# A change to a kernel

A Trainium2 kernel in Tile. Each change is traced through the code before it is run; then its result is given, and at the end why.

## The inputs

From the reference program:

~~~python
D_MODEL = 1024
BATCH = 1
SEQ = 1024
DEPTH = 4
N_MIXERS = 4
EPS = 1e-6
CONV_WIDTH = 1024
CONV_K = 3
FOX_HEADS = 8
FOX_HEAD_DIM = 128
FOX_WIDTH = FOX_HEADS * FOX_HEAD_DIM
Q_BLOCK = 128
GDN_HEADS = 8
GDN_HEAD_DIM = 128
GDN_WIDTH = GDN_HEADS * GDN_HEAD_DIM
GDN_CONV_K = 4
GDN_CHUNK = 64
SWA_HEADS = 16
SWA_KV_HEADS = 4
SWA_GROUP = SWA_HEADS // SWA_KV_HEADS
SWA_HEAD_DIM = 64
SWA_WIDTH = SWA_HEADS * SWA_HEAD_DIM
SWA_KV_WIDTH = SWA_KV_HEADS * SWA_HEAD_DIM
WINDOW = 128
ROPE_THETA = 10000.0
N_CONV_LAYERS = (DEPTH + 3) // 4
N_FOX_LAYERS = (DEPTH + 2) // 4
N_GDN_LAYERS = (DEPTH + 1) // 4
N_SWA_LAYERS = DEPTH // 4
kernel_name = "hybrid_interleaved_mixers"
_drawn_inputs = setup_inputs
def setup_inputs(seed: int = 0) -> dict:
    key = jax.random.key(seed)
    ks = jax.random.split(key, 24)
    f32 = jnp.float32
    D = D_MODEL
    def lin(k, shape):
        return jax.random.normal(k, shape, f32) * (shape[-2] ** -0.5)
    x = jax.random.normal(ks[0], (BATCH, SEQ, D), f32)
    offset = jax.random.randint(ks[1], (BATCH, 1), 0, 1024, dtype=jnp.int32)
    positions = offset + jnp.arange(SEQ, dtype=jnp.int32)[None, :]
    norm_w = 1.0 + 0.1 * jax.random.normal(ks[2], (DEPTH, D), f32)
    final_norm_w = 1.0 + 0.1 * jax.random.normal(ks[3], (D,), f32)
    conv_w_in = lin(ks[4], (N_CONV_LAYERS, D, 4 * CONV_WIDTH))
    conv_w_conv = jax.random.normal(ks[5], (N_CONV_LAYERS, CONV_K, CONV_WIDTH), f32) * (CONV_K ** -0.5)
    conv_w_out = lin(ks[6], (N_CONV_LAYERS, CONV_WIDTH, D))
    fox_w_in = lin(ks[7], (N_FOX_LAYERS, D, 4 * FOX_WIDTH + FOX_HEADS))
    fox_b_f = jax.random.uniform(ks[8], (N_FOX_LAYERS, FOX_HEADS), f32, 1.0, 5.0)
    fox_w_out = lin(ks[9], (N_FOX_LAYERS, FOX_WIDTH, D))
    gdn_w_in = lin(ks[10], (N_GDN_LAYERS, D, 4 * GDN_WIDTH + 2 * GDN_HEADS))
    gdn_w_conv = jax.random.normal(ks[11], (N_GDN_LAYERS, GDN_CONV_K, 3 * GDN_WIDTH), f32) * (GDN_CONV_K ** -0.5)
    gdn_a_log = jnp.log(jax.random.uniform(ks[12], (N_GDN_LAYERS, GDN_HEADS), f32, 1.0, 16.0))
    dt = jnp.exp(jax.random.uniform(ks[13], (N_GDN_LAYERS, GDN_HEADS), f32, math.log(1e-3), math.log(1e-1)))
    gdn_dt_bias = dt + jnp.log(-jnp.expm1(-dt))
    gdn_norm_w = 1.0 + 0.1 * jax.random.normal(ks[14], (N_GDN_LAYERS, GDN_HEAD_DIM), f32)
    gdn_w_out = lin(ks[15], (N_GDN_LAYERS, GDN_WIDTH, D))
    swa_w_in = lin(ks[16], (N_SWA_LAYERS, D, 2 * SWA_WIDTH + 2 * SWA_KV_WIDTH))
    swa_sinks = 0.5 * jax.random.normal(ks[17], (N_SWA_LAYERS, SWA_HEADS), f32)
    swa_w_out = lin(ks[18], (N_SWA_LAYERS, SWA_WIDTH, D))
    return {"x": x, "positions": positions, "norm_w": norm_w, "final_norm_w": final_norm_w,
            "conv_w_in": conv_w_in, "conv_w_conv": conv_w_conv, "conv_w_out": conv_w_out,
            "fox_w_in": fox_w_in, "fox_b_f": fox_b_f, "fox_w_out": fox_w_out,
            "gdn_w_in": gdn_w_in, "gdn_w_conv": gdn_w_conv, "gdn_a_log": gdn_a_log, "gdn_dt_bias": gdn_dt_bias,
            "gdn_norm_w": gdn_norm_w, "gdn_w_out": gdn_w_out,
            "swa_w_in": swa_w_in, "swa_sinks": swa_sinks, "swa_w_out": swa_w_out}
def setup_inputs(seed=0):
    import zlib
    import numpy as np
    out = dict(_drawn_inputs(seed))
    spreads = {}
    factors = {'swa_sinks': 22.402}
    for name, (base, spread) in spreads.items():
        noise = np.random.default_rng([zlib.crc32(name.encode()), seed]).standard_normal(out[name].shape)
        drawn = base * np.exp(spread * noise) if base else spread * noise
        out[name] = __import__('jax').numpy.asarray(drawn.astype(out[name].dtype))
    for name, factor in factors.items():
        out[name] = (out[name] * factor).astype(out[name].dtype)
    return out
~~~

## The kernel

This version passes the check below. Parts that the changes do not touch are left out, as marked.

~~~python
import itertools
import math
from contextlib import ExitStack
import numpy as np
import concourse.bass as bass
import concourse.tile as tile
from concourse import bass_utils, mybir
from concourse.masks import make_identity
from concourse._compat import with_exitstack
F32 = mybir.dt.float32
F32R = mybir.dt.float32r
I32 = mybir.dt.int32
# ... lines 13 to 16 left out
DRAM = bass.MemoryType.DRAM
P = 128
D = 1024
S = 1024
NC_ = D // P
NH = 2
HT = S // NH
EPS = 1e-6
WB = 6
NB = 3
# ... lines 27 to 33 left out
class Core:
    def __init__(self, ctx, tc, a):
# ... lines 36 to 38 left out
        self.const = ec(tc.tile_pool(name="const", bufs=1))
        self.act = ec(tc.tile_pool(name="act", bufs=1))
        self.wp = ec(tc.tile_pool(name="wp", bufs=1))
        self.wk = ec(tc.tile_pool(name="wk", bufs=1))
        self.small = ec(tc.tile_pool(name="small", bufs=2))
        self.ps = ec(tc.tile_pool(name="ps", bufs=1, space=PSUM))
        self.dram = ec(tc.tile_pool(name="dram", bufs=1, space=DRAM))
# ... lines 46 to 49 left out
        self.ident = self.const.tile([P, P], F32, name="ident")
        make_identity(nc, self.ident)
        self.ones = self.const.tile([P, P], F32, name="ones")
# ... lines 53 to 55 left out
        nc.gpsimd.affine_select(out=self.cmask, in_=self.cmask, pattern=[[-1, P]], compare_op=ALU.is_ge,
                                fill=1e30, base=0, channel_multiplier=1)
        self.mhalf = self.const.tile([P, 8], F32, name="mhalf")
        nc.vector.memset(self.mhalf, -0.5)
    def params(self):
        nc, a = self.nc, self.a
        rows = [("norm_w", 4 * NC_), ("conv_w_conv", 3 * NC_), ("gdn_norm_w", 1), ("final_norm_w", NC_)]
# ... lines 63 to 65 left out
        for nm, r in rows:
            src = a[nm].flatten().rearrange("(r p) -> r p", p=P)
# ... lines 68 to 73 left out
    def param_columns(self, prow, taps):
        nc, nr = self.nc, prow.shape[0]
        self.par = self.const.tile([P, nr], F32, name="par")
# ... lines 77 to 82 left out
    def col(self, nm, i):
        j = self.pcol[nm] + i
        return self.par[:, j:j + 1]
    def psum(self, tag, bufs=None):
        n = {"pj": 3, "tr": 2}.get(tag, 1) if bufs is None else bufs
        return self.ps.tile([P, 512], F32, name="ps_" + tag, tag=tag, bufs=n)
    def load_w(self, src, cols=P, eng=None):
        return [self.load_wk(src[j * 512:(j + 1) * 512, :], cols, eng) for j in range(2)]
    def load_wk(self, src, cols, eng=None):
        return self.split_w(self.raw_wk(src, cols), cols, eng)
    def raw_wk(self, src, cols):
        raw = self.wp.tile([P, 4, P], F32, name="wraw", bufs=3)
        self.nc.sync.dma_start(out=raw[:, :, :cols], in_=src.rearrange("(c p) n -> p c n", p=P))
        return raw
    def split_w(self, raw, cols, eng=None):
        nc = self.nc
        hi = self.wp.tile([P, 4, P], F32R, name="whi", bufs=WB)
        lo = self.wp.tile([P, 4, P], F32R, name="wlo", bufs=WB)
        nc.scalar.copy(hi[:, :, :cols], raw[:, :, :cols])
        (eng or nc.gpsimd).tensor_tensor(lo[:, :, :cols], raw[:, :, :cols], hi[:, :, :cols].bitcast(F32), op=ALU.subtract)
        return hi, lo
    def proj(self, w, half, m=P):
        return finish(self.proj_steps(w, half, m))
    def proj_steps(self, w, half, m=P, ps=None, cs=range(NC_)):
        nc = self.nc
        ps = self.psum("pj") if ps is None else ps
        for c in cs:
            hi, lo = w[c // 4]
            hi, lo = hi[:, c % 4, :m], lo[:, c % 4, :m]
            xhi, xlo = self.hhi[c][half], self.hlo[c][half]
            nc.tensor.matmul(ps[:m, :], hi, xhi, start=(c == 0), stop=False)
            nc.tensor.matmul(ps[:m, :], hi, xlo, start=False, stop=False)
            nc.tensor.matmul(ps[:m, :], lo, xhi, start=False, stop=(c == NC_ - 1))
            yield 64
        return ps
    def tmp(self, name, bufs=1):
# ... lines 119 to 123 left out
        ps = yield from self.proj_steps(w, half)
        y = self.Y[c][half]
        nc.scalar.activation(y, ps, AF.Tanh, scale=0.5)
        nc.vector.scalar_tensor_tensor(y, y, 1.0, ps, op0=ALU.add, op1=ALU.mult)
# ... lines 128 to 158 left out
    def start(self, layer, wsrc, st):
        nc = self.nc
        x = self.a["x"]
        E = mybir.EngineType
        scratch = itertools.cycle(("t", "cs", "sz"))
        xb, raws = [], []
        for b in range(8):
            xb.append(st.tile([P, D], F32, name="xb", bufs=8))
# ... lines 167 to 176 left out
        def stats(half, b, qs, q):
            src = xb[half * 4 + b][:, qs]
# ... lines 179 to 184 left out
        def turn(half, b, c):
            pt = pts[half][c]
# ... lines 187 to 195 left out
        with self.tc.manual_schedule(engines={E.PE, E.Activation, E.DVE}):
            for half in range(NH):
                ssqs.append(self.small.tile([P, 4, 2], F32, name="ssq"))
# ... lines 199 to 242 left out
    def out_half(self, half, wload, nxt, last):
# ... lines 244 to 253 left out
        for fo in range(NC_):
# ... lines 255 to 273 left out
            if last and fo == 4:
                for b in range(4):
                    ots[b] = self.fin.tile([P, D], F32, name="ot", bufs=8)
                    pt = self.out_rows(half, b, 0)
# ... lines 278 to 282 left out
        st = self.psum("ov")
# ... lines 284 to 292 left out
        for q in range(2):
            for b in range(4):
# ... lines 295 to 297 left out
                src = pts[b] if q else o
# ... lines 299 to 303 left out
    def out_rows(self, half, b, q):
        pt = self.psum("tr") if b % 2 else self.psum("sc", 2)
# ... lines 306 to 308 left out
def layer_conv(k, out):
    nc = k.nc
    w_in = k.a["conv_w_in"][0]
    with k.tc.tile_pool(name="cv", bufs=2) as p:
        k.start(0, [w_in[:, j * 1024:j * 1024 + P] for j in (1, 2)], p)
        for f in range(NC_):
# ... lines 315 to 323 left out
            def one_c(h):
                ps = k.proj(w["c"], h)
                cs = p.tile([P, HT], F32, name="cs", bufs=2)
                nc.scalar.copy(cs, ps)
                return cs
            def one_v(h, cs):
                ps = k.proj(w["v"], h)
                ins = nc.vector.tensor_tensor(u[:, 2 + h * HT:2 + (h + 1) * HT], ps, cs, op=ALU.mult)
# ... lines 332 to 359 left out
            cs = [one_c(h) for h in range(2)]
            t = [one_v(h, cs[h]) for h in range(2)]
# ... lines 362 to 372 left out
def layer_fox(k, out):
    nc = k.nc
    w_in = k.a["fox_w_in"][0]
    sc = 1.0 / math.sqrt(128.0)
    wload = lambda j, hd: k.load_w(w_in[:, j * 1024 + hd * P:j * 1024 + (hd + 1) * P])
    with k.tc.tile_pool(name="fx", bufs=1) as p:
        def keys(w, h):
            ps = yield from k.proj_steps(w, h)
            hi = p.tile([P, HT], F32R, name="khi", bufs=3)
            lo = p.tile([P, HT], F32R, name="klo", bufs=3)
            nc.scalar.copy(hi, ps)
            nc.vector.tensor_tensor(lo, ps, hi.bitcast(F32), op=ALU.subtract)
            return hi, lo
        def queries(w, h):
            ps = yield from k.proj_steps(w, h)
# ... lines 388 to 390 left out
            nc.vector.scalar_tensor_tensor(lo, ps, -sc, hi.bitcast(F32), op0=ALU.mult, op1=ALU.subtract)
            return hi, lo
        def wvalues(hd):
            w = []
            c0 = 2048 + hd * P
            for j in range(4):
                rows = w_in[j * 256:(j + 1) * 256, :].rearrange("(c p) n -> p c n", p=P)
                if hd:
                    raw = k.wp.tile([P, 2, 256], F32, name="wraw", bufs=3)
                    hi = k.wp.tile([P, 2, 256], F32R, name="whi", bufs=WB)
                    lo = k.wp.tile([P, 2, 256], F32R, name="wlo", bufs=WB)
                else:
                    flat = lambda nm, dt, bufs: p.tile([P, 528], dt, name=nm, bufs=bufs).rearrange("p (c n) -> p c n", n=264)
                    raw = p.tile([P, S], F32, name="c_b" if j % 2 else "c_m", bufs=1)[:, :528].rearrange("p (c n) -> p c n", n=264)
                    hi = flat("phi" if j % 2 else "plo", F32R, 2)
                    lo = flat("lg", F32R, 5)
                    nc.sync.dma_start(out=raw[:, :, 256:264], in_=rows[:, :, 4096:4104])
                nc.sync.dma_start(out=raw[:, :, 0:256], in_=rows[:, :, c0:c0 + 256])
                nc.scalar.copy(hi, raw)
                nc.gpsimd.tensor_tensor(lo, raw, hi.bitcast(F32), op=ALU.subtract)
                w.append((hi, lo))
            return w
        def values(w, b, fl):
            n = 256 if fl is None else 264
            ps = k.psum("pj")[:, :n]
            tok = slice((b % 4) * P, (b % 4 + 1) * P)
# ... lines 417 to 425 left out
            nc.vector.scalar_tensor_tensor(lo, ps[:, 0:256], 0.5, hi.bitcast(F32), op0=ALU.mult, op1=ALU.subtract)
# ... lines 427 to 430 left out
        ks0 = [(yield from keys(wk_, 0))]
        qs0 = [(yield from queries(wq, 0))]
        cd = k.dram.tile([8, S], F32, name="cd")
        g64 = lambda nm: p.tile([P, 8, 8], F32, name=nm)
        fl, ab, pre = g64("fl"), g64("fab"), g64("fpre")
        bf = p.tile([P, 8], F32, name="bf")
        nc.sync.dma_start(out=bf, in_=k.a["fox_b_f"][0].partition_broadcast(P))
        tri = p.tile([P, P], F32, name="tri")
        nc.gpsimd.memset(tri, 1.0)
        nc.gpsimd.affine_select(out=tri, in_=tri, pattern=[[1, P]], compare_op=ALU.is_ge,
                                fill=0.0, base=0, channel_multiplier=-1)
        def gates():
            nc.vector.tensor_tensor(fl, fl, bf.unsqueeze(1).broadcast_to([P, 8, 8]), op=ALU.add)
            nc.vector.scalar_tensor_tensor(ab, fl, -1.0, fl, op0=ALU.mult, op1=ALU.max)
            nc.scalar.activation(ab, ab, AF.Exp, scale=-1.0)
            nc.scalar.activation(ab, ab, AF.Ln, bias=1.0)
            nc.vector.scalar_tensor_tensor(fl, fl, 0.0, ab, op0=ALU.min, op1=ALU.subtract)
            nc.vector.memset(pre[:, 0, :], 0.0)
            for b in range(1, 8):
                nc.vector.tensor_tensor(pre[:, b, :], pre[:, b - 1, :], fl[:, b - 1, :], op=ALU.add)
            flat = lambda t: t.rearrange("p b h -> p (b h)")
# ... lines 452 to 463 stand in the diff
                wv = wvalues(0)
                ks.append(finish(keys(wk_, 1)))
                qs.append(finish(queries(wq, 1)))
                vs = [values(wv, b, fl) for b in range(8)]
                gates()
            else:
                wk_, wq = wload(1, hd), wload(0, hd)
                ks = [finish(keys(wk_, h)) for h in range(NH)]
                qs = [finish(queries(wq, h)) for h in range(NH)]
            c_b = p.tile([P, S], F32, name="c_b", bufs=1)
            nc.sync.dma_start(out=c_b, in_=cd[hd:hd + 1, :].broadcast_to([P, S]))
            c_m = p.tile([P, 8, P], F32, name="c_m", bufs=1)
            nc.gpsimd.tensor_tensor(c_m, c_b.rearrange("p (b k) -> p b k", k=P),
                                    k.cmask.unsqueeze(1).broadcast_to([P, 8, P]), op=ALU.add)
            if hd and hd % 2 == 0:
                wv = wvalues(hd)
                vs = [values(wv, b, None) for b in range(8)]
            wz = wload(3, hd)
            for h in range(NH):
# ... lines 483 to 486 left out
            for j in range(4):
                pq = []
                for i in (2 * j, 2 * j + 1):
                    pq.append(fox_probs(k, p, i, qs, ks, c_b, c_m))
                ov = k.psum("ov")
                qw = 2 * P
                for kk in range(j + 1):
                    pt = k.psum("tr")
# ... lines 495 to 497 left out
                    for kb in (2 * kk, 2 * kk + 1):
                        off = at
                        for qi in range(2):
                            if kb > 2 * j + qi:
                                continue
                            src = pq[qi][kb // 4][:, (kb % 4) * P:(kb % 4 + 1) * P]
                            nc.tensor.transpose(pt[:, at:at + P], src, k.ident)
                            at += P
                        offs.append((kb, off, at - off))
                    hi = p.tile([P, 528], F32R, name="phi", bufs=2)
                    lo = p.tile([P, 528], F32R, name="plo", bufs=2)
                    nc.scalar.copy(hi[:, :at], pt[:, :at])
                    nc.vector.tensor_tensor(lo[:, :at], pt[:, :at], hi[:, :at].bitcast(F32), op=ALU.subtract)
                    for kb, off, w in offs:
                        vhi, vlo = vs[kb]
                        ksl = slice((hd % 2) * P, (hd % 2 + 1) * P)
# ... lines 514 to 521 left out
def fox_probs(k, p, i, qs, ks, c_b, c_m):
    nc = k.nc
    qhi, qlo = qs[i // 4]
    qsl = slice((i % 4) * P, (i % 4 + 1) * P)
    qhi, qlo = qhi[:, qsl], qlo[:, qsl]
    n = (i + 1) * P
    mx = k.small.tile([P, 4], F32, name="mx", bufs=6)
    su = k.small.tile([P, 4], F32, name="su", bufs=6)
# ... lines 530 to 532 left out
    for k0 in range(0, n, HT):
        w = min(HT, n - k0)
        khi, klo = ks[k0 // HT]
        ps = k.psum("sc", 2)
# ... lines 537 to 539 left out
        lg = p.tile([P, 528], F32, name="lg", bufs=5)
        diag = k0 + w == n
        wd = w - P if diag else w
        if wd:
            nc.vector.tensor_tensor_reduce(lg[:, :wd], ps[:, :wd], c_b[:, k0:k0 + wd], 1.0, m, ALU.add, ALU.min,
# ... lines 545 to 547 left out
        if diag:
            nc.vector.tensor_tensor_reduce(lg[:, wd:w], ps[:, wd:w], c_m[:, i, :], 1.0, m, ALU.add, ALU.min,
                                           mx[:, mi:mi + 1])
            m = mx[:, mi:mi + 1]
        out.append((lg, w))
    for t, (lg, w) in enumerate(out):
        nc.scalar.activation(lg[:, :w], lg[:, :w], AF.Exp, bias=m, scale=-1.0, accum_out=su[:, t:t + 1])
    if len(out) > 1:
        nc.vector.tensor_tensor(su[:, 0:1], su[:, 0:1], su[:, 1:2], op=ALU.add)
    nc.vector.reciprocal(su[:, 3:4], su[:, 0:1])
    for lg, w in out:
        nc.vector.tensor_scalar(lg[:, :w], lg[:, :w], su[:, 3:4], None, op0=ALU.mult)
# ... lines 560 to 582 left out
        nc.scalar.activation(s1, an, AF.Sin, scale=0.5)
        nc.vector.scalar_tensor_tensor(nn, an, -1.0, an, op0=ALU.mult, op1=ALU.max)
        nc.scalar.activation(nn, nn, AF.Sin, scale=-0.5, bias=hpi)
# ... lines 586 to 591 left out
def layer_swa(k, out):
    nc = k.nc
    w_in = k.a["swa_w_in"][0]
    with k.tc.tile_pool(name="sw", bufs=1) as p:
# ... lines 596 to 604 left out
        nc.gpsimd.affine_select(out=band[:, :P], in_=band[:, :P], pattern=[[1, P]], compare_op=ALU.is_gt,
                                fill=1e30, base=0, channel_multiplier=-1)
        nc.gpsimd.affine_select(out=band[:, P:], in_=band[:, P:], pattern=[[-1, P]], compare_op=ALU.is_ge,
                                fill=1e30, base=0, channel_multiplier=1)
# ... lines 609 to 639 left out
        def split_keys(m, h):
# ... lines 641 to 643 left out
            for u in range(2):
                src = slice(u * 64, u * 64 + 64)
# ... lines 646 to 650 left out
        def queries(w, g, h):
# ... lines 652 to 654 left out
            for u in range(2):
                q = p.tile([P, HT], F32R, name="qst", bufs=4)
                src = slice(u * 64, u * 64 + 64)
                hs = slice(odd * 64, odd * 64 + 64)
# ... lines 659 to 693 left out
        for j in range(4):
            raw = k.wp.tile([P, 2, 256], F32, name="wraw", bufs=3)
# ... lines 696 to 706 left out
        with k.tc.manual_schedule(engines={mybir.EngineType.PE}):
# ... lines 708 to 723 left out
            for n in range(64 + 4):
                g, i = n // 8, n % 8
                if i == 0 and g < 8:
                    if n:
                        finish(fill)
                    fill, bud[0] = window(g), 0
# ... lines 730 to 734 left out
                for s in range(3):
                    stage(n - (0, 2, 3)[s])
                    if n == 31 and s == 0:
                        for h in range(NH):
# ... lines 739 to 744 left out
                    if g < 7:
                        slot(fill, 2 * 64 if g == 3 else 4 * 64 // 3)
                    elif g == 7:
                        if n * 3 + s < 56 * 3 + 7:
                            k.split_y(n * 3 + s - 56 * 3, 0)
                        if slot(fill, 85):
                            fill = out
# ... lines 752 to 754 left out
def swa_block(k, p, g, i, q, kk, vv, sk, band):
    nc = k.nc
    kv = g // 2
    hs = slice((kv % 2) * 64, (kv % 2) * 64 + 64)
    qsl = slice((i % 4) * P, (i % 4 + 1) * P)
    kbs = [i - 1, i] if i else [0]
    n = len(kbs) * P
    ps = k.psum("sc", 2).rearrange("p (u n) -> p u n", u=2)
    lg = p.tile([P, HT], F32, name="lg", bufs=3).rearrange("p (u n) -> p u n", u=2)
    st = k.small.tile([P, 4, 2], F32, name="st", bufs=6)
    runs = []
    for kb in kbs:
        if runs and runs[-1][0] == kb // 4:
            runs[-1][2] += P
        else:
            runs.append([kb // 4, (kb % 4) * P, P])
    for u in range(2):
        at = 0
        for h, k0, w in runs:
            kh, kl = kk[g // 4, h]
            nc.tensor.matmul(ps[:, u, at:at + w], q[u][:, qsl], kh[kv % 2][:, k0:k0 + w], start=True, stop=False)
            nc.tensor.matmul(ps[:, u, at:at + w], q[u][hs, qsl], kl[hs, k0:k0 + w], start=False, stop=True)
            at += w
    for u in range(2):
        hd = 2 * g + u
        nc.vector.tensor_tensor_reduce(lg[:, u, :n], ps[:, u, :n], band[:, 2 * P - n:], 1.0, sk[:, 1, hd:hd + 1],
                                       ALU.add, ALU.min, st[:, 0, u:u + 1])
    for u in range(2):
        nc.scalar.activation(lg[:, u, :n], lg[:, u, :n], AF.Exp, bias=st[:, 0, u:u + 1], scale=-1.0,
                             accum_out=st[:, 1, u:u + 1])
    nc.vector.tensor_tensor(st[:, 2, :], st[:, 0, :], sk[:, 0, 2 * g:2 * g + 2], op=ALU.add)
    nc.scalar.activation(st[:, 2, :], st[:, 2, :], AF.Exp)
    nc.vector.tensor_tensor(st[:, 2, :], st[:, 2, :], st[:, 1, :], op=ALU.add)
    nc.vector.reciprocal(st[:, 3, :], st[:, 2, :])
    nc.gpsimd.tensor_tensor(lg[:, :, :n], lg[:, :, :n], st[:, 3, :].unsqueeze(2).broadcast_to([P, 2, n]), op=ALU.mult)
    yield
    pt = k.psum("tr")
    for j in range(len(kbs)):
        for u in range(2):
            nc.tensor.transpose(pt[:, (2 * j + u) * P:(2 * j + u + 1) * P], lg[:, u, j * P:(j + 1) * P], k.ident)
    hi = p.tile([P, HT], F32R, name="phi", bufs=2)
    lo = p.tile([P, HT], F32R, name="plo", bufs=2)
    nc.scalar.copy(hi[:, :2 * n], pt[:, :2 * n])
    nc.vector.tensor_tensor(lo[:, :2 * n], pt[:, :2 * n], hi[:, :2 * n].bitcast(F32), op=ALU.subtract)
    yield
    ov = k.psum("ov")
    for j, kb in enumerate(kbs):
# ... lines 802 to 805 left out
    nc.scalar.copy(o[0:64, 0:P], ov[64:128, 0:P])
    nc.scalar.copy(o[64:128, 0:P], ov[0:64, P:2 * P])
    nc.vector.tensor_tensor(o[0:64, 0:P], ov[0:64, 0:P], o[0:64, 0:P], op=ALU.add)
    nc.vector.tensor_tensor(o[64:128, 0:P], ov[64:128, P:2 * P], o[64:128, 0:P], op=ALU.add)
    yield
    y = k.Y[g][i // 4][:, qsl]
    nc.vector.tensor_tensor(y, y, o[:, 0:P], op=ALU.mult)
    yield "end"
class Gdn:
    def __init__(self, k, p):
        self.k, self.p = k, p
        nc = self.nc = k.nc
        self.w_in = k.a["gdn_w_in"][0]
        dt = lambda nm: [[k.dram.tile([P, HT], F32, name=f"{nm}{hd}_{h}") for h in range(NH)] for hd in range(8)]
        self.kT_d, self.kd_d, self.E_d, self.LT_d = dt("gkT"), dt("gkd"), dt("gE"), dt("gLT")
        self.T_d = [[k.dram.tile([P, 32 * 32], F32, name=f"gT{b}_{t}") for t in range(2)] for b in range(2)]
        self.won = p.tile([P, 1], F32, name="won")
        nc.vector.tensor_scalar(self.won, k.col("gdn_norm_w", 0), 0.5, None, op0=ALU.mult)
# ... lines 824 to 860 stand in the diff
        nc.scalar.activation(q, wt, AF.Ln)
        nc.vector.scalar_tensor_tensor(wt, wt, -1.0, e, op0=ALU.add, op1=ALU.subtract)
        nc.scalar.activation(e, q, AF.Exp, scale=-1.0)
# ... lines 864 to 900 stand in the diff
        k, p, nc = self.k, self.p, self.nc
        ps = yield from k.proj_steps(w, h)
        tap = lambda j: k.taps[:, j * 24 + grp:j * 24 + grp + 1]
        cb = p.tile([P, HT + 3], F32, name="cb", bufs=2)
        nc.scalar.copy(cb[:, 3:], ps)
        if h == 0:
            nc.vector.memset(cb[:, 0:3], 0.0)
            self.halo[grp] = p.tile([P, 3], F32, name="halo", bufs=3)
            nc.gpsimd.tensor_copy(self.halo[grp], cb[:, HT:HT + 3])
        else:
            nc.gpsimd.tensor_copy(cb[:, 0:3], self.halo[grp])
        u = p.tile([P, HT], F32, name="cu", bufs=2)
        nc.scalar.mul(u, ps, tap(3))
        for j, eng in ((2, nc.vector), (1, nc.vector), (0, nc.vector)):
            eng.scalar_tensor_tensor(u, cb[:, j:j + HT], tap(j), u, op0=ALU.mult, op1=ALU.add)
        o = p.tile([P, HT], F32, name=name, bufs=bufs)
        nc.scalar.activation(o, u, AF.Tanh)
        nc.vector.scalar_tensor_tensor(o, o, 1.0, u, op0=ALU.add, op1=ALU.mult)
        return o
    def to_tokens(self, t):
        pt = self.k.psum("tr")
        for c in range(4):
            self.nc.tensor.transpose(pt[:, c * P:(c + 1) * P], t[:, c * P:(c + 1) * P], self.k.ident)
        return pt.rearrange("p (c d) -> p c d", d=P)
    def sumsq(self, pt, name):
        nc, p = self.nc, self.p
        ss = p.tile([P, 4], F32, name=name, bufs=3)
        for c in range(4):
            jk = p.tile([P, P], F32, name="jk", bufs=1)
            nc.scalar.activation(jk, pt[:, c, :], AF.Square, accum_out=ss[:, c:c + 1])
        return ss
    def keys(self, hd, h, w):
        k, p, nc = self.k, self.p, self.nc
        b4 = lambda t: t.rearrange("p (c d) -> p c d", d=P)
        hs = slice(h * HT, (h + 1) * HT)
        E = p.tile([P, HT], F32, name="TT", bufs=NB)
        nc.sync.dma_start(out=E, in_=self.g_d[hd:hd + 1, hs].broadcast_to([P, HT]))
        kr = yield from self.conv_steps(w, 8 + hd, h, "kT", NB)
        nc.sync.dma_start(out=self.kT_d[hd][h], in_=kr)
        yield None
        pt = self.to_tokens(kr)
        rk = self.sumsq(pt, "rk")
# ... lines 943 to 954 stand in the diff
        for c in range(4):
            nc.scalar.mul(kd[:, c, :], pt[:, c, :], kq[:, 3, c:c + 1])
        nc.sync.dma_start(out=self.kd_d[hd][h], in_=kd)
        nc.scalar.activation(E, E, AF.Exp)
        nc.gpsimd.affine_select(out=b4(E), in_=b4(E), pattern=[[0, 4], [1, P]], compare_op=ALU.is_ge,
                                fill=0.0, base=0, channel_multiplier=-1)
        nc.gpsimd.tensor_tensor(b4(E), b4(E), rk.unsqueeze(2).broadcast_to([P, 4, P]), op=ALU.mult)
        nc.sync.dma_start(out=self.E_d[hd][h], in_=E)
        yield None
        pb = k.psum("ov")
        nc.tensor.transpose(pb[0:4, 0:P], kq[:, 0, :], k.ident)
        row = p.tile([P, P], F32, name="sn", bufs=3)[0:4]
        nc.scalar.copy(row, pb[0:4, 0:P])
        nc.sync.dma_start(out=self.br_d[hd][h].rearrange("o (c t) -> (o c) t", t=P), in_=row)
        br = p.tile([P, HT], F32, name="qT", bufs=2)
        nc.sync.dma_start(out=br, in_=self.br_d[hd][h].broadcast_to([P, HT]))
        nc.gpsimd.tensor_tensor(br, br, E, op=ALU.mult)
        yield None
        pa = k.psum("sc", 2)
        for c in range(4):
            cs = slice(c * P, (c + 1) * P)
            nc.tensor.matmul(pa[:, cs], kr[:, cs], kr[:, cs], start=True, stop=True)
        LT = p.tile([P, HT], F32, name="LT", bufs=3)
        nc.vector.tensor_tensor(LT, pa, br, op=ALU.mult)
        nc.sync.dma_start(out=self.LT_d[hd][h], in_=LT)
        self.blocks(hd, h)
        yield None
    def blocks(self, hd, h):
        if hd % 4 == 0 and h == 0:
            self.U = self.p.tile([P, 32, 32], F32, name="sU", bufs=2)
        lt = self.LT_d[hd][h].rearrange("j (c i) -> c j i", i=P)
        for q in range(4):
            at = (hd % 4) * 32 + h * 16 + q * 4
            qs = slice(32 * q, 32 * q + 32)
            self.nc.sync.dma_start(out=self.U[at:at + 4], in_=lt[:, qs, qs])
    def solve(self, b, U):
# ... lines 991 to 995 left out
        for i in range(1, 32):
            step = HT // i
            for n0 in range(0, i, step):
# ... lines 999 to 1002 left out
                nc.vector.tensor_tensor(v, T[:, n0:i, n0:n1].rearrange("p j n -> p n j"),
                                        U[:, n0:i, i].unsqueeze(1).broadcast_to([P, n, m]), op=ALU.mult)
                yield
                nc.vector.tensor_reduce(T[:, i, n0:n1], v, axis=AX.X, op=ALU.add, negate=True)
# ... lines 1007 to 1017 left out
    def loads(self, hd, h):
        k, p, nc = self.k, self.p, self.nc
        LT = p.tile([P, HT], F32, name="LT", bufs=3)
        nc.sync.dma_start(out=LT, in_=self.LT_d[hd][h])
        TT = p.tile([P, 4, P], F32, name="TT", bufs=NB)
        nc.gpsimd.memset(TT, 0.0)
        T1 = p.tile([P, 4, 64], F32, name="T1", bufs=1)
        nc.gpsimd.memset(T1, 0.0)
        base = (hd % 4) * 32 + h * 16
        for q in range(4):
            qs = slice(32 * q, 32 * q + 32)
            src = [self.T_d[hd // 4][t][base + q * 4:base + q * 4 + 4, :].rearrange("c (r n) -> r c n", n=32) for t in range(2)]
            nc.sync.dma_start(out=TT[qs, :, qs], in_=src[1])
            if q < 3:
                nc.sync.dma_start(out=T1[qs, :, 32:64] if q == 1 else T1[qs, :, 0:32], in_=src[0])
        kT = p.tile([P, HT], F32, name="kT", bufs=NB)
        nc.sync.dma_start(out=kT, in_=self.kT_d[hd][h])
        return LT, TT, T1, kT
    def merge(self, LT, TT, T1):
        k, p, nc = self.k, self.p, self.nc
        LT = LT.rearrange("p (c i) -> p c i", i=P)
        ps = k.psum("pj")
        v32 = lambda a, rows: ps[rows, a:a + 128].rearrange("p (c n) -> p c n", n=32)
        fst = [slice(64 * q, 64 * q + 32) for q in range(2)]
        snd = [slice(64 * q + 32, 64 * q + 64) for q in range(2)]
        Q = p.tile([P, 4, 32], F32, name="Q", bufs=1)
        for q in range(2):
            for c in range(4):
                nc.tensor.matmul(v32(0, snd[q])[:, c, :], LT[fst[q], c, snd[q]], T1[fst[q], c, 0:32], start=True, stop=True)
# ... lines 1047 to 1065 left out
        for c in range(4):
            nc.tensor.matmul(v64(lo)[:, c, :], Q6[up, c, :], TT[up, c, up], start=True, stop=True)
        nc.scalar.copy(TT[lo, :, up], v64(lo))
        yield 44
    def wload(self, j, hd):
        if hd < 8:
            self.w[j] = self.k.load_w(self.w_in[:, j * 1024 + hd * P:j * 1024 + (hd + 1) * P])
    def prepare(self, hd, h):
        k, p, nc = self.k, self.p, self.nc
        hs = slice(h * HT, (h + 1) * HT)
        LT, TT, T1, kT = self.ahead.pop(0)
        E = p.tile([P, HT], F32, name="LT", bufs=3)
        nc.sync.dma_start(out=E, in_=self.E_d[hd][h])
        eg = p.tile([P, HT], F32, name="LT", bufs=3)
        nc.sync.dma_start(out=eg, in_=self.eg_d[hd:hd + 1, hs].broadcast_to([P, HT]))
        mg = self.merge(LT, TT, T1)
        def mixed(steps):
            n = 0
            while True:
# ... lines 1085 to 1089 left out
                if n == LAG:
                    yield from self.values()
                if n % 2 == 0:
                    yield next(mg, 0)
        q = yield from mixed(self.conv_steps(self.w[0], hd, h, "qT", 2))
        if h:
            self.wload(0, hd + 1)
        yield from mg
        v = yield from self.conv_steps(self.w[2], 16 + hd, h, "cv", 2)
# ... lines 1099 to 1101 left out
        if nxt < 16:
            self.ahead.append(self.loads(nxt // 2, nxt % 2))
        sq = self.sumsq(self.to_tokens(q), "sq")
        nc.vector.tensor_scalar(sq, sq, EPS * 128.0, EPS * EPS * 128.0, op0=ALU.mult, op1=ALU.add)
        yield 43
        pq = k.psum("tr")
        for c in range(4):
            cs = slice(c * P, (c + 1) * P)
            nc.tensor.matmul(pq[:, cs], kT[:, cs], q[:, cs], start=True, stop=True)
            if c % 2:
                yield 43
        QK = p.tile([P, HT], F32, name="QK", bufs=2)
        nc.vector.tensor_tensor(QK, pq, E, op=ALU.mult)
        nc.gpsimd.tensor_tensor(q, q, eg, op=ALU.mult)
        self.vals.append((v, hd, h))
        self.prep[hd, h] = [kT, TT, q, sq, QK]
    def values(self):
        for v, hd, h in self.vals:
            vb = self.p.tile([P, 4, P], F32, name="vb", bufs=2)
            self.nc.vector.tensor_tensor(vb, self.to_tokens(v), self.colb(0, hd, h), op=ALU.mult)
            self.prep[hd, h].append(vb)
            yield 43
        self.vals = []
    def kd_load(self, n):
        if n < 64:
            kd = self.p.tile([P, P], F32, name="kd", bufs=3)
            self.nc.sync.dma_start(out=kd, in_=self.kd_d[n // 8][n // 4 % 2][:, (n % 4) * P:(n % 4 + 1) * P])
            self.kds.append(kd)
    def scan(self, hd, h):
        k, p, nc = self.k, self.p, self.nc
        kT, TT, qd, sq, QK, vb = self.prep.pop((hd, h))
        st = self.st if h else None
        so = p.tile([P, 4], F32, name="so", bufs=2)
        late = []
        for c in range(4):
            cs = slice(c * P, (c + 1) * P)
# ... lines 1138 to 1140 left out
            ps = k.psum("sc", 2)
            if st is None:
                r = vb[:, c, :]
            else:
                nc.tensor.matmul(ps[:, 0:P], kT[:, cs], st, start=True, stop=True)
                r = p.tile([P, P], F32, name="r", bufs=2)
                nc.vector.scalar_tensor_tensor(r, ps[:, 0:P], self.kg[:, hd * 2 + h, c:c + 1], vb[:, c, :],
                                               op0=ALU.mult, op1=ALU.add)
            yield
            nc.tensor.matmul(ps[:, P:2 * P], TT[:, c, :], r, start=True, stop=True)
            vn = p.tile([P, P], F32, name="vn", bufs=3)
            ins = nc.vector.tensor_copy(vn, ps[:, P:2 * P])
            with k.tc.issue_after(ins.ins):
                self.advance(1, 1)
            yield
            sn = None
            if n < 7:
                nc.tensor.matmul(ps[:, 2 * P:3 * P], kd, vn, start=True, stop=True)
                sn = p.tile([P, P], F32, name="sn", bufs=3)
# ... lines 1160 to 1166 stand in the diff
            late.append((c, st, vn))
            if c == 0:
                if self.tail:
                    yield from self.tail()
                ov = k.psum("ov")
            else:
                for e, s0, v0 in late:
                    es = slice(e * P, (e + 1) * P)
                    if s0 is not None:
                        nc.tensor.matmul(ov[:, es], qd[:, es], s0, start=True, stop=False)
                    nc.tensor.matmul(ov[:, es], QK[:, es], v0, start=(s0 is None), stop=True)
                for e, _, _ in late:
                    es = slice(e * P, (e + 1) * P)
                    jk = p.tile([P, P], F32, name="jk", bufs=1)
                    nc.scalar.activation(jk, ov[:, es], AF.Square, accum_out=so[:, e:e + 1])
                late = []
            st = sn
            yield
        self.st = st
        nc.vector.scalar_tensor_tensor(so, so, 1.0 / 128.0, sq, op0=ALU.mult, op1=ALU.add)
        nc.gpsimd.tensor_tensor(so, so, k.mhalf[:, 0:4], op=ALU.pow)
        os_ = p.tile([P, 4, P], F32, name="os", bufs=1)
        nc.vector.tensor_tensor(os_, ov.rearrange("p (c d) -> p c d", d=P), so.unsqueeze(2).broadcast_to([P, 4, P]),
                                op=ALU.mult)
        def tail():
            pt = self.to_tokens(os_.rearrange("p c d -> p (c d)"))
            y = k.Y[hd][h]
            nc.vector.scalar_tensor_tensor(y, pt.rearrange("p c d -> p (c d)"), self.won, y, op0=ALU.mult, op1=ALU.mult)
# ... lines 1195 to 1201 left out
def layer_gdn(k, out):
    with k.tc.tile_pool(name="gd", bufs=1) as p:
        g = Gdn(k, p)
        g.prep, g.kds, g.ahead, g.w, g.vals, g.tail, g.sol = {}, [], [], {}, [], None, {}
        run = lambda it: [None for _ in it]
# ... lines 1207 to 1211 left out
        def gate(c, h):
            if h:
                zload(c + 1)
            yield from k.gate2_steps(zs[c], c, h)
        zload(0)
        zload(1)
        yield from gate(0, 0)
        half = gate(1, 0)
        for _ in range(2):
            yield next(half)
        g.gate_setup()
        with k.tc.manual_schedule(engines={mybir.EngineType.PE}):
            def take(it, n):
                for _ in range(n):
                    next(it, None)
            other = k.gate2_steps(zs[0], 0, 1)
            for _ in range(8):
                take(half, 1)
# ... lines 1230 to 1238 stand in the diff
            def stage(n):
                if n in stages:
                    take(stages[n], 1)
            for n in range(18):
                if n < 16:
                    hd, h = n // 2, n % 2
                    cur = g.keys(hd, h, g.w[1])
                    if h:
                        g.wload(1, hd + 1)
                    stages[n] = cur
# ... lines 1249 to 1261 stand in the diff
                if n == 15:
                    g.ahead.append(g.loads(0, 0))
                    for j in range(2):
                        g.kd_load(j)
            take(zfill, 30)
            for j in (0, 2):
                g.wload(j, 0)
            g.advance(1, 24)
            fill = itertools.chain(*(g.prepare(i // 2, i % 2) for i in range(16)),
                                   itertools.islice(out, 6), g.values(), out)
            done = 0
            for i in range(16):
                while len(g.prep.get((i // 2, i % 2), ())) < 6:
                    next(fill)
                for j, _ in enumerate(g.scan(i // 2, i % 2)):
                    if i == 14 and j < 7:
                        k.split_y(j, 0)
                    while done < FILL // HOPS:
                        c = next(fill)
# ... lines 1281 to 1293 left out
def hybrid(ctx, tc, layers, *aps):
    a = dict(zip(_INS + ["rope_cols", "out"], aps))
    k = Core(ctx, tc, a)
    if layers[0] != 0:
        with tc.tile_pool(name="st", bufs=1) as p:
# ... lines 1299 to 1301 left out
    if 3 in layers and 0 not in layers:
        with tc.tile_pool(name="rt", bufs=1) as p:
            rope_tables(k, p)
    outs, body = [], []
    for i, l in enumerate(layers):
        last = i == len(layers) - 1
        wload = lambda fo, l=l: k.load_w(a[W_OUT[l]][0, :, fo * P:(fo + 1) * P])
        outs.append([k.out_half(half, wload, None if last else layers[i + 1], last) for half in range(NH)])
        body.append(LAYERS[l](k, outs[i][0]))
    for i, (first, second) in enumerate(outs):
        finish(body[i])
        if i == len(layers) - 1:
            k.fin = ctx.enter_context(tc.tile_pool(name="fin", bufs=1))
            body.append(iter(()))
# ... lines 1316 to 1320 left out
_INS = ["x", "positions", "norm_w", "final_norm_w", "conv_w_in", "conv_w_conv", "conv_w_out",
        "fox_w_in", "fox_b_f", "fox_w_out", "gdn_w_in", "gdn_w_conv", "gdn_a_log", "gdn_dt_bias",
# ... lines 1323 to 1325 left out
def rope_cols():
    half = 32
    f = 10000.0 ** (-np.arange(half) / half)
    sg = np.concatenate([-2.0 * np.ones(half), 2.0 * np.ones(half)])
    return np.ascontiguousarray(np.stack([np.tile(f, 4), np.tile(sg, 2)], 1).astype(np.float32))
def kernel(**inputs):
    import concourse.bacc as _bacc
    from concourse.bass_utils import run_bass_kernel_spmd as _run
    nc = _bacc.Bacc("TRN2", target_bir_lowering=False, num_devices=1)
    arrays, args = {}, []
    for name in _INS:
        arr = np.ascontiguousarray(inputs[name])
        arrays[f"in_{name}_dram"] = arr
        args.append(nc.dram_tensor(f"in_{name}_dram", arr.shape, mybir.dt.from_np(arr.dtype), kind="ExternalInput").ap())
    cols = rope_cols()
    arrays["rope_cols_dram"] = cols
    args.append(nc.dram_tensor("rope_cols_dram", cols.shape, F32, kind="ExternalInput").ap())
    for i, (shape, dtype) in enumerate(_OUTS):
        args.append(nc.dram_tensor(f"out_{i}_dram", shape, mybir.dt.from_np(np.dtype(dtype)), kind="ExternalOutput").ap())
# ... lines 1345 to 1348 left out
~~~

## The check

Each version is built for the chip and then run in the instruction-level simulator with its race detector on. The run must end, and the outputs must be finite and agree with the reference within bounds. A version can fail by a data race, a semaphore race, a deadlock, NaN or inf, wrong values, a read of memory that it has not written, or a refusal by the build. The simulator fills memory that was never written with NaN and refuses most reads of bytes that still belong to an earlier tile. Tile gives a tile its slot at its first write; tiles of one tag take their slots in the order in which the code first writes them, while other ready work may be reordered; a deadlock over slots is found when the kernel is built.

## Change 1, to the kernel above

~~~diff
--- before.py
+++ after.py
@@ -452,12 +452,11 @@
             ps = k.psum("tr")
             nc.tensor.matmul(ps[:, 0:64], tri, flat(fl), start=True, stop=False)
             nc.tensor.matmul(ps[:, 0:64], k.ones, flat(pre), start=False, stop=True)
-            nc.vector.tensor_copy(flat(ab), ps[:, 0:64])
+            nc.vector.tensor_copy(ab, ps[:, 0:64].rearrange("p (b h) -> p h b", h=8))
             nc.tensor.transpose(ps[0:64, 128:256], flat(ab), k.ident)
             rows = p.tile([P, P], F32, name="frow")[0:64]
             nc.vector.tensor_copy(rows, ps[0:64, 128:256])
-            for b in range(8):
-                nc.sync.dma_start(out=cd[:, b * P:(b + 1) * P], in_=rows[b * 8:(b + 1) * 8, :])
+            nc.sync.dma_start(out=cd.rearrange("h (b t) -> (h b) t", t=P), in_=rows)
         for hd in range(8):
             if hd == 0:
                 ks, qs = ks0, qs0
@@ -824,37 +823,41 @@
         self.halo = {}
     def gate_setup(self):
         k, p, nc = self.k, self.p, self.nc
-        w = self.wg = []
-        for j in range(2):
-            raw = k.wp.tile([P, 4, P], F32, name="wraw", bufs=3)
-            nc.vector.memset(raw[:, :, 8:32], 0.0)
-            src = self.w_in[j * 512:(j + 1) * 512, 4096:4112].rearrange("(c p) n -> p c n", p=P)
-            nc.sync.dma_start(out=raw[:, :, 0:8], in_=src[:, :, 0:8])
-            nc.sync.dma_start(out=raw[:, :, 32:40], in_=src[:, :, 8:16])
-            w.append(k.split_w(raw, 40))
-        pc = self.pc = p.tile([40, 2], F32, name="pc")
-        nc.sync.dma_start(out=pc[32:40, 0:1], in_=k.a["gdn_dt_bias"][0].rearrange("(h o) -> h o", o=1))
-        nc.sync.dma_start(out=pc[32:40, 1:2], in_=k.a["gdn_a_log"][0].rearrange("(h o) -> h o", o=1))
-        nc.scalar.activation(pc[32:40, 1:2], pc[32:40, 1:2], AF.Exp)
-        nc.vector.tensor_scalar(pc[32:40, 1:2], pc[32:40, 1:2], -1.0, None, op0=ALU.mult)
+        self.wg = k.load_w(self.w_in[:, 4096:4112], 16)
+        pc = self.pc = p.tile([P, 2, 8], F32, name="pc")
+        nc.sync.dma_start(out=pc[:, 0, :], in_=k.a["gdn_dt_bias"][0].partition_broadcast(P))
+        nc.sync.dma_start(out=pc[:, 1, :], in_=k.a["gdn_a_log"][0].partition_broadcast(P))
+        nc.scalar.activation(pc[:, 1, :], pc[:, 1, :], AF.Exp)
+        nc.vector.tensor_scalar(pc[:, 1, :], pc[:, 1, :], -1.0, None, op0=ALU.mult)
+        self.tri = p.tile([P, P], F32, name="vn", bufs=3)
+        nc.gpsimd.memset(self.tri, 1.0)
+        nc.gpsimd.affine_select(out=self.tri, in_=self.tri, pattern=[[1, P]], compare_op=ALU.is_ge,
+                                fill=0.0, base=0, channel_multiplier=-1)
         self.g_d, self.eg_d = (k.dram.tile([8, S], F32, name=n) for n in ("g_d", "eg_d"))
-        self.egl_d = k.dram.tile([8, 8], F32, name="egl_d")
         self.br_d = [[k.dram.tile([1, HT], F32, name=f"gbr{hd}_{h}") for h in range(NH)] for hd in range(8)]
-        self.cols = []
+        self.cols = p.tile([P, 4, 8, 8], F32, name="cols")
         self.kg = p.tile([P, 16, 4], F32, name="kg")
-        self.egl = p.tile([P, 64], F32, name="egl")
-    def gates(self, h):
+        self.egl = p.tile([P, 8, 8], F32, name="egl")
+    def gates(self):
         k, p, nc = self.k, self.p, self.nc
-        A = slice(32, 40)
-        pc = self.pc
-        hs = slice(h * HT, (h + 1) * HT)
-        ps = yield from k.proj_steps(self.wg, h, 40)
-        R = p.tile([P, HT], F32, name="QK", bufs=2)
-        nc.gpsimd.memset(R, 0.0)
-        nc.scalar.activation(R[0:8, :], ps[0:8, :], AF.Tanh, scale=0.5)
-        nc.vector.tensor_scalar(R[0:8, :], R[0:8, :], 0.5, 0.5, op0=ALU.mult, op1=ALU.add)
-        x, e, wt, q = (p.tile([P, HT], F32, name=n, bufs=m)[A] for n, m in (("cv", 2), ("cu", 2), ("LT", 3), ("qT", 2)))
-        nc.vector.tensor_scalar(x, ps[A, :], pc[A, 0:1], None, op0=ALU.add)
+        pc, cols = self.pc, self.cols
+        lg = []
+        for h in range(NH):
+            ps = yield from k.proj_steps(self.wg, h, 16)
+            lg.append(p.tile([P, HT], F32, name="cv", bufs=2)[0:16])
+            nc.scalar.copy(lg[h], ps[0:16, :])
+        yield None
+        pt = k.psum("tr")
+        for b in range(8):
+            nc.tensor.transpose(pt[:, b * 16:(b + 1) * 16], lg[b // 4][:, (b % 4) * P:(b % 4 + 1) * P], k.ident[:16, :16])
+        lt = pt[:, 0:P].rearrange("p (b a) -> p a b", a=16)
+        tmp = p.tile([P, 8, 8, 8], F32, name="QK", bufs=2)
+        x, e, wt, q, eg = (tmp[:, i] for i in range(5))
+        par = lambda i: pc[:, i, :].unsqueeze(2).broadcast_to([P, 8, 8])
+        nc.vector.tensor_tensor(x, lt[:, 8:16, :], par(0), op=ALU.add)
+        beta = cols[:, 0]
+        nc.scalar.activation(beta, lt[:, 0:8, :], AF.Tanh, scale=0.5)
+        nc.vector.tensor_scalar(beta, beta, 0.5, 0.5, op0=ALU.mult, op1=ALU.add)
         nc.vector.scalar_tensor_tensor(e, x, -1.0, x, op0=ALU.mult, op1=ALU.max)
         nc.scalar.activation(e, e, AF.Exp, scale=-1.0)
         nc.vector.tensor_scalar(wt, e, 1.0, None, op0=ALU.add)
@@ -864,37 +867,30 @@
         nc.vector.tensor_tensor(e, e, wt, op=ALU.mult)
         nc.vector.scalar_tensor_tensor(x, x, 0.0, q, op0=ALU.max, op1=ALU.add)
         nc.vector.tensor_tensor(x, x, e, op=ALU.subtract)
-        nc.vector.tensor_scalar(x, x, pc[A, 1:2], None, op0=ALU.mult)
-        keep = p.tile([P, HT], F32, name="qT", bufs=2)[A]
-        nc.vector.memset(keep, 1.0)
-        nc.vector.memset(keep.rearrange("p (c t) -> p c t", t=P)[:, :, 0:1], 0.0)
-        nc.vector.tensor_tensor_scan(R[A, :], keep, x, 0.0, op0=ALU.mult, op1=ALU.add)
-        G = R[A, :]
-        nc.sync.dma_start(out=self.g_d[:, hs], in_=G)
-        nc.scalar.activation(e, G, AF.Exp)
-        nc.sync.dma_start(out=self.eg_d[:, hs], in_=e)
-        el = k.small.tile([40, 4], F32, name="el")
-        e3 = e.rearrange("p (c t) -> p c t", t=P)
-        nc.vector.tensor_copy(el[A, :], e3[:, :, P - 1])
-        nc.sync.dma_start(out=self.egl_d[:, h * 4:(h + 1) * 4], in_=el[A, :])
-        nc.scalar.copy(q, R[0:8, :])
-        nc.vector.scalar_tensor_tensor(R[64:72, :], q, -1.0, e, op0=ALU.mult, op1=ALU.mult)
-        G3 = G.rearrange("p (c t) -> p c t", t=P)
-        nc.vector.tensor_tensor(x.rearrange("p (c t) -> p c t", t=P), G3[:, :, P - 1:P].broadcast_to([8, 4, P]), G3,
-                                op=ALU.subtract)
-        nc.scalar.activation(R[96:104, :], x, AF.Exp)
+        nc.vector.tensor_tensor(x, x, par(1), op=ALU.mult)
         yield None
-        pt = k.psum("tr")
-        for c in range(4):
-            nc.tensor.transpose(pt[:, c * P:(c + 1) * P], R[:, c * P:(c + 1) * P], k.ident)
-        cols = p.tile([P, 4, 4, 8], F32, name=f"cols{h}")
-        nc.vector.tensor_copy(cols, pt.rearrange("p (c a e) -> p c a e", a=4, e=32)[:, :, :, 0:8])
-        self.cols.append(cols)
-        if h:
-            nc.sync.dma_start(out=self.egl, in_=self.egl_d.rearrange("a b -> (a b)").partition_broadcast(P))
+        flat = lambda t: t.rearrange("p h b -> p (h b)")
+        ps = k.psum("tr")
+        nc.tensor.matmul(ps[:, 0:64], self.tri, flat(x), start=True, stop=True)
+        nc.tensor.matmul(ps[:, 64:128], k.ones, flat(x), start=True, stop=True)
+        G = cols[:, 1]
+        nc.vector.tensor_copy(flat(G), ps[:, 0:64])
+        nc.scalar.activation(flat(eg), ps[:, 0:64], AF.Exp)
+        nc.scalar.activation(flat(self.egl), ps[:, 64:128], AF.Exp)
+        nc.vector.tensor_tensor(flat(cols[:, 3]), ps[:, 64:128], flat(G), op=ALU.subtract)
+        nc.scalar.activation(cols[:, 3], cols[:, 3], AF.Exp)
+        nc.vector.scalar_tensor_tensor(cols[:, 2], beta, -1.0, eg, op0=ALU.mult, op1=ALU.mult)
         yield None
+        for i, (src, dst) in enumerate(((G, self.g_d), (eg, self.eg_d))):
+            nc.tensor.transpose(ps[0:64, 128 + i * P:128 + (i + 1) * P], flat(src), k.ident)
+            row = p.tile([P, P], F32, name="sn", bufs=3)[0:64]
+            nc.vector.tensor_copy(row, ps[0:64, 128 + i * P:128 + (i + 1) * P])
+            nc.sync.dma_start(out=dst.rearrange("h (b t) -> (h b) t", t=P), in_=row)
+        yield None
+    def col(self, q, hd, h):
+        return self.cols[:, q, hd, h * 4:(h + 1) * 4]
     def colb(self, q, hd, h):
-        return self.cols[h][:, :, q, hd].unsqueeze(2).broadcast_to([P, 4, P])
+        return self.col(q, hd, h).unsqueeze(2).broadcast_to([P, 4, P])
     def conv(self, w, grp, h, name, bufs):
         return finish(self.conv_steps(w, grp, h, name, bufs))
     def conv_steps(self, w, grp, h, name, bufs):
@@ -943,12 +939,12 @@
         nc.vector.tensor_scalar(rk, rk, EPS, None, op0=ALU.add)
         nc.gpsimd.tensor_tensor(rk, rk, k.mhalf[:, 0:4], op=ALU.pow)
         kq = p.tile([P, 4, 4], F32, name="kq", bufs=3)
-        ins = nc.vector.tensor_tensor(kq, self.cols[h][:, :, :, hd].rearrange("p c q -> p q c"),
+        ins = nc.vector.tensor_tensor(kq, self.cols[:, :, hd, h * 4:(h + 1) * 4],
                                       rk.unsqueeze(1).broadcast_to([P, 4, 4]), op=ALU.mult)
         with k.tc.issue_after(ins.ins):
             for c in range(4):
                 cs = slice(c * P, (c + 1) * P)
-                nc.vector.tensor_scalar(E[:, cs], E[:, cs], self.cols[h][:, c, 1, hd:hd + 1], 0.0,
+                nc.vector.tensor_scalar(E[:, cs], E[:, cs], self.col(1, hd, h)[:, c:c + 1], 0.0,
                                         op0=ALU.subtract, op1=ALU.min)
         nc.gpsimd.tensor_copy(self.kg[:, hd * 2 + h, :], kq[:, 2, :])
         kd = p.tile([P, 4, P], F32, name="vb", bufs=2)
@@ -1160,7 +1156,7 @@
                 if st is None:
                     ins = nc.vector.tensor_copy(sn, ps[:, 2 * P:3 * P])
                 else:
-                    ins = nc.vector.scalar_tensor_tensor(sn, st, self.egl[:, hd * 8 + n:hd * 8 + n + 1],
+                    ins = nc.vector.scalar_tensor_tensor(sn, st, self.egl[:, hd, n:n + 1],
                                                          ps[:, 2 * P:3 * P], op0=ALU.mult, op1=ALU.add)
                 with k.tc.issue_after(ins.ins):
                     self.advance(1, 1)
@@ -1230,9 +1226,8 @@
                 take(other, 1)
             take(half, 1)
             take(other, 1)
-            gts = [g.gates(h) for h in range(NH)]
-            for it in gts:
-                take(it, 9)
+            gts = g.gates()
+            take(gts, 17)
             zfill = itertools.chain(gate(1, 1), *(gate(c, h) for c in range(2, 8) for h in range(NH)))
             g.wload(1, 0)
             stages = {}
@@ -1249,13 +1244,18 @@
                 else:
                     cur = zfill
                 take(cur, 5)
-                if 0 < n < 3:
-                    take(gts[n - 1], 2)
+                if n == 0:
+                    take(gts, 1)
                 stage(n - 1)
                 take(cur, 4 if n < 16 else 3)
                 take(zfill, 3)
                 stage(n - 1)
                 take(zfill, 3)
+                if n == 0:
+                    take(zfill, 4)
+                    take(gts, 1)
+                    take(zfill, 3)
+                    take(gts, 1)
                 stage(n - 2)
                 if 9 <= n < 15:
                     g.advance(0, 12)
~~~

### Trace

1. Hunks in order.
 - Fox `gates`: `ab` is written head-major from `ps[:, 0:64]`, and eight DMAs into `cd` become one.
 - `gate_setup`: 16-column weights, `pc` as `[P, 2, 8]`, `self.tri` in tag "vn", one `cols` tile, no `egl_d`, `egl` as `[P, 8, 8]`.
 - `gates()`: one generator for both halves; tags "cv", "QK", "sn", PSUM "pj" and "tr"; DRAM `g_d` and `eg_d`.
 - `col`/`colb`, `keys` and `scan`: new indices into `cols` and `egl`.
 - Main loop: `take(gts, 17)` before the loop; three `take(gts, 1)` inside trip `n == 0`.

2. Fox. Column b*8+h of `ps` goes to `ab[:, h, b]`, so `flat(ab)` has column h*8+b. The transpose makes row h*8+b of `rows`, [64, 128]. `cd.rearrange("h (b t) -> (h b) t", t=P)` puts row h*8+b at element h*1024 + b*128, a uniform step of 128. The values reach the same places as the eight old DMAs. The vector copy has one PSUM input and an SBUF output, which is legal.

3. Weights and projection. `load_w(..., 16)` fills `raw[:, :, :16]`, and `split_w` reads and writes only `:cols`. `proj_steps(self.wg, h, 16)` reads `hi[:, c % 4, :16]`. No unwritten columns are read, so the removed memset of 8:32 is not needed.

4. Space. `cols` is 4*8*8*4 = 1024 bytes, against two old tiles of 512 bytes. `egl` stays at 256. `pc` grows from 8 to 64 bytes. `tmp` is 512 floats, the same as "QK" at HT. Growth is small. `tri` takes one of three "vn" slots and is last read in `gates`, before any `scan` begins.

5. Gate arithmetic. `pt[:, b*16 + a]` holds block b, row a; `lt` is [P, 16, 8], with rows 0:8 beta and 8:16 decay, matching weight columns 0:8 and 8:16. `x` becomes head-by-block. `tri` keeps 1 where q - k >= 0, so its product is the inclusive cumulative sum inside each 128-token block, the same as the old scan that reset at each chunk. The all-ones product gives the block total. `cols[:, 3]` is exp(total - G), `cols[:, 2]` is -beta*eg, and `egl` is exp(total). Each old quantity has its counterpart.

6. PSUM in `gates`. Could `start=True` on columns 64:128 spoil columns 0:64? The Trainium skill's PSUM page says `first_mm` clears bits and not data; both groups are single matmuls, so nothing more accumulates. The subtract takes `ps[:, 64:128]` from PSUM and `G` from SBUF, one PSUM input. The later transposes land at columns 128:384 of the same 512-column bank. Tile orders engines that share it.

7. Generator counts. Each `proj_steps` yields 8 times, two make 16, and the `yield None` after the loop is the 17th. So `take(gts, 17)` stops with both `lg` copies emitted and nothing else: no transposes, no `cols`, no `g_d`. The next call emits the transposes and `x`. The one after emits the cumulative sums, `cols` and `egl`. The last emits the rows and the DMAs to `g_d` and `eg_d`.

8. Before the change, `take(it, 9)` per half ran 8 projection yields and then everything up to the first `yield None`. That included `nc.sync.dma_start(out=self.g_d[:, hs], in_=G)`. Both halves of `g_d` were therefore written before `for n in range(18)`. The new code moves that write into trip 0. Who reads `g_d` first?

9. Trip n=0: `hd, h = 0, 0` and `cur = g.keys(0, 0, g.w[1])`. Then `take(cur, 5)` runs. The body of `keys` up to its first yield starts with `E = p.tile([P, HT], F32, name="TT", bufs=NB)` and `nc.sync.dma_start(out=E, in_=self.g_d[hd:hd + 1, hs].broadcast_to([P, HT]))`, and only then `conv_steps`. The first `next(cur)` thus traces a read of `g_d[0, 0:512]`. At that point `gts` stands at its 17th yield. The first in-loop `take(gts, 1)` comes after `take(cur, 5)`, and the write of `g_d` comes at the third, at the end of the trip.

10. Can Tile reorder so that the write goes first? It derives dependencies from the order in which accesses are traced: here a read and then a write, so the write must follow the read. No earlier write of `g_d` is printed; the tile is created in `gate_setup`, and its only writes are in `gates`. No schedule fills those 512 elements before the DMA takes them. The DRAM tile has not had its first write.

11. Later readers. `keys(0, 1)` at n=1 and every later one start after `g_d` is complete. `cols` is first read by `keys(0, 0)` after its `yield None`. `take(cur, 5)` plus `take(cur, 4)` reach exactly that yield, the 9th, and the continuation runs in `stage(0)` at n=1, after `cols` was written. `eg_d` and `egl` are read in `prepare` and `scan`, much later. Only the first `E` load is too early.

12. Consequence if the read were let through: `E` would carry the NaN fill into the subtract and min. That is downstream of the unwritten read itself.

13. Weighing. The arithmetic, shapes and space hold. The read of `g_d` by `keys(0, 0)` before its only write is certain on every schedule, and it is met first. The forecast is a failure by a read of memory never written; NaN is the second possibility, should the read itself not be refused.

Verdict before the run: it reads memory that it has not written, or goes out of bounds (chance of passing: 4 in 100).

### Result

The version produced NaN or inf.

~~~text
NonfiniteError: g_d_9462 has 65536 nan elements, 100%
~~~

## Trying a fix

Step 9 found it. The 65536 NaN elements of `g_d_9462` are that broadcast's `[P, HT]`, 128 × 512. The repair must trace the load after the third `take(gts, 1)`; moving it behind the first `yield None` of `keys` keeps the spread-out gates, and no other printed reader is early.

~~~diff
--- before.py
+++ after.py
@@ -930,9 +930,9 @@
         b4 = lambda t: t.rearrange("p (c d) -> p c d", d=P)
         hs = slice(h * HT, (h + 1) * HT)
-        E = p.tile([P, HT], F32, name="TT", bufs=NB)
-        nc.sync.dma_start(out=E, in_=self.g_d[hd:hd + 1, hs].broadcast_to([P, HT]))
         kr = yield from self.conv_steps(w, 8 + hd, h, "kT", NB)
         nc.sync.dma_start(out=self.kT_d[hd][h], in_=kr)
         yield None
+        E = p.tile([P, HT], F32, name="TT", bufs=NB)
+        nc.sync.dma_start(out=E, in_=self.g_d[hd:hd + 1, hs].broadcast_to([P, HT]))
         pt = self.to_tokens(kr)
         rk = self.sumsq(pt, "rk")
~~~

The ninth `next` of `keys(0, 0)` stops before the moved load, which is then traced at n=1, after both halves of `g_d` are written. `E` is first used further down, and no space is added. The new risk is the order in tag "TT": `loads(0, 0)` now takes its slot before the last `E`. Three slots leave room, since earlier `E` tiles are released by code already traced. A hidden second fault weighs somewhat more. Chance of passing: 88 in 100.

The patched version passed the check.

The run confirms that tracing the `E` load behind the first `yield None` of `keys` removes the failure; the patched version was not run on a chip. The patch cures the fault and leaves change 1 whole. It traces the load behind the key projection. Finishing `gts` before `take(cur, 5)` in trip 0 would also order the write first, at the cost of the spread-out gate steps.

## Why change 1 failed

The deciding rule comes from the code's trace order: Tile takes its dependencies from it, so a write traced after a read must follow that read and cannot supply its data. The load stood at the top of `keys` in the starting kernel too; there `take(it, 9)` per half had already traced both `g_d` writes before the loop.

A chip would be harmed too: by the code's order, the decays of head 0's first half would come from whatever the DRAM held.

The trace in hindsight. The cause was right, and steps 7 to 10 decided it.

The outcome was ranked the wrong way round in step 13, which made NaN "the second possibility, should the read itself not be refused". The read was not refused as unwritten; the report is of NaN, found in `g_d` itself, so it says nothing of the carry into the subtract and min in step 12.

The other counts hold on recounting: 8 + 8 + 1 yields, the 9th yield of `keys`, 1024 bytes of `cols`, PSUM columns 128:384. The patched version settles the fox, space and PSUM doubts as far as the simulator goes. No second fault showed.

To carry over. When a change splits a generator so that its DRAM writes move into a later `take`, count the yields up to each write, and up to each read of that tensor in every other generator, and see that in the order of the takes the write is traced first. A load at the top of a reader is traced at its first `next`, whatever the place where its value is used.
